# Relayout of the DRAM scratch tensors for the attention queries and attention outputs, with the DMAs that fill and read them

A Trainium2 kernel in Tile, reviewed for correctness before it was run.

## The reference

~~~python
import jax, jax.numpy as jnp
from jax import lax
import numpy as np
D_MODEL = 1024
BATCH = 1
SEQ = 1024
DEPTH = 2
HEAD_DIM = 64
NSA_HEADS = 8
NSA_KV_HEADS = 2
CMP_LEN = 32
CMP_STRIDE = 16
SEL_LEN = 64
SEL_TOPK = 16
NSA_WINDOW = 512
SWA_HEADS = 8
SWA_KV_HEADS = 2
SWA_WINDOW = 128
Q_BLOCK = 128
MLSTM_HEADS = 4
MLSTM_QK_DIM = 128
MLSTM_V_DIM = 256
MLSTM_CHUNK = 64
CONV_WIDTH = 4
FFN_HIDDEN = -(-8 * D_MODEL // (3 * 256)) * 256
RMS_EPS = 1e-6
NEG_INF = -1e30
FORCE_SCORE = 1e9
NSA_REP = NSA_HEADS // NSA_KV_HEADS
SWA_REP = SWA_HEADS // SWA_KV_HEADS
AB_SPLITS = (NSA_HEADS * HEAD_DIM,) + (NSA_KV_HEADS * HEAD_DIM,) * 6 + (NSA_HEADS * 3, SWA_HEADS * HEAD_DIM, SWA_KV_HEADS * HEAD_DIM, SWA_KV_HEADS * HEAD_DIM)
AB_IN = sum(AB_SPLITS)
AB_MIX = (NSA_HEADS + SWA_HEADS) * HEAD_DIM
C_SPLITS = (2 * MLSTM_HEADS * MLSTM_QK_DIM, MLSTM_HEADS * MLSTM_V_DIM, MLSTM_HEADS * MLSTM_V_DIM, MLSTM_HEADS, MLSTM_HEADS)
C_IN = sum(C_SPLITS)
C_MIX = MLSTM_HEADS * MLSTM_V_DIM
kernel_name = 'nsa_swasink_mlstm_hybrid'
def _split(z, sizes):
    idx = np.cumsum(np.array(sizes))[:-1].tolist()
    return jnp.split(z, idx, axis=-1)
def rmsnorm(x, g):
    xf = x.astype(jnp.float32)
    y = xf * lax.rsqrt(jnp.mean(xf * xf, axis=-1, keepdims=True) + RMS_EPS)
    return (y * g.astype(jnp.float32)).astype(x.dtype)
def swiglu(x, wg, wu, wd):
    return (jax.nn.silu(x @ wg) * (x @ wu)) @ wd
def masked_softmax(logits, mask):
    p = jax.nn.softmax(jnp.where(mask, logits, NEG_INF), axis=-1)
    return jnp.where(mask, p, 0.0)
def selection_map(seq):
    nc = (seq - CMP_LEN) // CMP_STRIDE + 1
    ns = seq // SEL_LEN
    cs = np.arange(nc, dtype=np.int32)[:, None] * CMP_STRIDE
    ss = np.arange(ns, dtype=np.int32)[None, :] * SEL_LEN
    return ((cs < ss + SEL_LEN) & (cs + CMP_LEN > ss)).astype(np.float32)
def compress_kv(kv, pos, w1, w2):
    b, t = kv.shape[:2]
    nc = (t - CMP_LEN) // CMP_STRIDE + 1
    idx = np.arange(nc, dtype=np.int32)[:, None] * CMP_STRIDE + np.arange(CMP_LEN, dtype=np.int32)[None, :]
    blk = kv[:, idx] + pos[None, None, :, None, :]
    blk = blk.transpose(0, 3, 1, 2, 4).reshape(b, kv.shape[2], nc, CMP_LEN * HEAD_DIM)
    return jax.nn.silu(blk @ w1) @ w2
def nsa_attention(q, kc, vc, ksel, vsel, kwin, vwin, gates):
    b, t = q.shape[:2]
    nc = kc.shape[2]
    nb = t // Q_BLOCK
    ns = t // SEL_LEN
    topk = min(SEL_TOPK, ns)
    scale = HEAD_DIM ** -0.5
    sel_map = jnp.asarray(selection_map(t))
    cmp_end = jnp.asarray(np.arange(nc, dtype=np.int32) * CMP_STRIDE + CMP_LEN - 1)
    ksb = ksel.reshape(b, ns, SEL_LEN, NSA_KV_HEADS, HEAD_DIM).transpose(0, 3, 1, 2, 4)
    vsb = vsel.reshape(b, ns, SEL_LEN, NSA_KV_HEADS, HEAD_DIM).transpose(0, 3, 1, 2, 4)
    pad = ((0, 0), (NSA_WINDOW, 0), (0, 0), (0, 0))
    kwp = jnp.pad(kwin, pad)
    vwp = jnp.pad(vwin, pad)
    span = NSA_WINDOW + Q_BLOCK
    gather = jax.vmap(jax.vmap(lambda kb, ix: kb[ix]))
    blocks = jnp.arange(ns, dtype=jnp.int32)
    def block(n):
        start = n * Q_BLOCK
        qb = lax.dynamic_slice_in_dim(q, start, Q_BLOCK, axis=1).transpose(0, 2, 3, 1, 4)
        gb = lax.dynamic_slice_in_dim(gates, start, Q_BLOCK, axis=1).transpose(0, 2, 3, 1, 4)
        tq = start + jnp.arange(Q_BLOCK, dtype=jnp.int32)
        s = jnp.einsum('bgrtd,bgcd->bgrtc', qb, kc).astype(jnp.float32) * scale
        p_c = masked_softmax(s, cmp_end[None, :] <= tq[:, None])
        o_c = jnp.einsum('bgrtc,bgcd->bgrtd', p_c.astype(vc.dtype), vc)
        imp = jnp.einsum('bgrtc,cs->bgts', p_c, sel_map)
        cur = tq // SEL_LEN
        valid = blocks[None, :] * SEL_LEN <= tq[:, None]
        forced = (blocks[None, :] == 0) | (blocks[None, :] == cur[:, None]) | (blocks[None, :] == cur[:, None] - 1)
        score = jnp.where(forced, FORCE_SCORE, jnp.where(valid, imp, NEG_INF))
        top_s, top_i = lax.top_k(score, topk)
        kg = gather(ksb, top_i)
        vg = gather(vsb, top_i)
        kpos = top_i[..., None] * SEL_LEN + jnp.arange(SEL_LEN, dtype=jnp.int32)
        m_s = (top_s > NEG_INF * 0.5)[..., None] & (kpos <= tq[:, None, None])
        m_s = m_s.reshape(b, NSA_KV_HEADS, 1, Q_BLOCK, topk * SEL_LEN)
        s = jnp.einsum('bgrtd,bgtkjd->bgrtkj', qb, kg).astype(jnp.float32) * scale
        p_s = masked_softmax(s.reshape(b, NSA_KV_HEADS, NSA_REP, Q_BLOCK, topk * SEL_LEN), m_s)
        o_s = jnp.einsum('bgrtm,bgtmd->bgrtd', p_s.astype(vg.dtype), vg.reshape(b, NSA_KV_HEADS, Q_BLOCK, topk * SEL_LEN, HEAD_DIM))
        kw = lax.dynamic_slice_in_dim(kwp, start, span, axis=1)
        vw = lax.dynamic_slice_in_dim(vwp, start, span, axis=1)
        sp = start - NSA_WINDOW + jnp.arange(span, dtype=jnp.int32)
        m_w = (sp[None, :] >= 0) & (sp[None, :] <= tq[:, None]) & (tq[:, None] - sp[None, :] < NSA_WINDOW)
        s = jnp.einsum('bgrtd,bsgd->bgrts', qb, kw).astype(jnp.float32) * scale
        p_w = masked_softmax(s, m_w)
        o_w = jnp.einsum('bgrts,bsgd->bgrtd', p_w.astype(vw.dtype), vw)
        o = gb[..., 0:1] * o_c + gb[..., 1:2] * o_s + gb[..., 2:3] * o_w
        return o.transpose(0, 3, 1, 2, 4).reshape(b, Q_BLOCK, NSA_HEADS * HEAD_DIM)
    out = lax.map(block, jnp.arange(nb, dtype=jnp.int32))
    return out.transpose(1, 0, 2, 3).reshape(b, t, NSA_HEADS * HEAD_DIM)
def swa_sink_attention(q, k, v, sinks):
    b, t = q.shape[:2]
    nb = t // Q_BLOCK
    span = SWA_WINDOW + Q_BLOCK
    scale = HEAD_DIM ** -0.5
    pad = ((0, 0), (SWA_WINDOW, 0), (0, 0), (0, 0))
    kp = jnp.pad(k, pad)
    vp = jnp.pad(v, pad)
    sink = sinks.astype(jnp.float32).reshape(1, SWA_KV_HEADS, SWA_REP, 1, 1)
    def block(n):
        start = n * Q_BLOCK
        qb = lax.dynamic_slice_in_dim(q, start, Q_BLOCK, axis=1).transpose(0, 2, 3, 1, 4)
        kb = lax.dynamic_slice_in_dim(kp, start, span, axis=1)
        vb = lax.dynamic_slice_in_dim(vp, start, span, axis=1)
        tq = start + jnp.arange(Q_BLOCK, dtype=jnp.int32)
        sp = start - SWA_WINDOW + jnp.arange(span, dtype=jnp.int32)
        mask = (sp[None, :] >= 0) & (sp[None, :] <= tq[:, None]) & (tq[:, None] - sp[None, :] < SWA_WINDOW)
        logits = jnp.where(mask, jnp.einsum('bgrtd,bsgd->bgrts', qb, kb).astype(jnp.float32) * scale, NEG_INF)
        mx = jnp.maximum(logits.max(axis=-1, keepdims=True), sink)
        e = jnp.exp(logits - mx)
        p = e / (e.sum(axis=-1, keepdims=True) + jnp.exp(sink - mx))
        o = jnp.einsum('bgrts,bsgd->bgrtd', p.astype(vb.dtype), vb)
        return o.transpose(0, 3, 1, 2, 4).reshape(b, Q_BLOCK, SWA_HEADS * HEAD_DIM)
    out = lax.map(block, jnp.arange(nb, dtype=jnp.int32))
    return out.transpose(1, 0, 2, 3).reshape(b, t, SWA_HEADS * HEAD_DIM)
def nsa_swa_mixer(h, w_in, gate_bias, pos_k, pos_v, ck_w1, ck_w2, cv_w1, cv_w2, sinks, w_out):
    b, t, _ = h.shape
    qa, kc, vc, ks, vs, kw, vw, g, qb, kb, vb = _split(h @ w_in, AB_SPLITS)
    kv = lambda a: a.reshape(b, t, NSA_KV_HEADS, HEAD_DIM)
    qa = qa.reshape(b, t, NSA_KV_HEADS, NSA_REP, HEAD_DIM)
    kc = compress_kv(kv(kc), pos_k, ck_w1, ck_w2)
    vc = compress_kv(kv(vc), pos_v, cv_w1, cv_w2)
    gates = jax.nn.sigmoid(g + gate_bias).reshape(b, t, NSA_KV_HEADS, NSA_REP, 3)
    o_a = nsa_attention(qa, kc, vc, kv(ks), kv(vs), kv(kw), kv(vw), gates)
    qb = qb.reshape(b, t, SWA_KV_HEADS, SWA_REP, HEAD_DIM)
    kb = kb.reshape(b, t, SWA_KV_HEADS, HEAD_DIM)
    vb = vb.reshape(b, t, SWA_KV_HEADS, HEAD_DIM)
    o_b = swa_sink_attention(qb, kb, vb, sinks)
    return jnp.concatenate([o_a, o_b], axis=-1) @ w_out
def causal_depthwise_conv(x, w, bias):
    ch = x.shape[-1]
    y = lax.conv_general_dilated(x, w[:, None, :].astype(x.dtype), window_strides=(1,), padding=((CONV_WIDTH - 1, 0),), dimension_numbers=('NWC', 'WIO', 'NWC'), feature_group_count=ch)
    return y + bias
def mlstm_chunkwise(q, k, v, logi, logf):
    b, nh, t, dk = q.shape
    dv = v.shape[-1]
    L = MLSTM_CHUNK
    nc = t // L
    def chunks(a):
        return jnp.moveaxis(a.reshape(a.shape[:2] + (nc, L) + a.shape[3:]), 2, 0)
    causal = jnp.tril(jnp.ones((L, L), dtype=bool))
    def step(carry, inp):
        C, n, m = carry
        qc, kc, vc, ic, fc = inp
        bcum = jnp.cumsum(fc, axis=-1)
        a = bcum + m[..., None]
        D = jnp.where(causal, bcum[..., :, None] - bcum[..., None, :] + ic[..., None, :], -jnp.inf)
        mt = jnp.maximum(a, D.max(axis=-1))
        w_inter = jnp.exp(a - mt)
        S = jnp.einsum('bhtd,bhsd->bhts', qc, kc) * jnp.exp(D - mt[..., None])
        num = w_inter[..., None] * jnp.einsum('bhtd,bhdv->bhtv', qc, C) + jnp.einsum('bhts,bhsv->bhtv', S, vc)
        den = w_inter * jnp.einsum('bhtd,bhd->bht', qc, n) + S.sum(axis=-1)
        hc = num / jnp.maximum(jnp.abs(den), jnp.exp(-mt))[..., None]
        bl = bcum[..., -1]
        wl = bl[..., None] - bcum + ic
        m_new = jnp.maximum(bl + m, wl.max(axis=-1))
        decay = jnp.exp(bl + m - m_new)
        w = jnp.exp(wl - m_new[..., None])
        C_new = decay[..., None, None] * C + jnp.einsum('bhs,bhsd,bhsv->bhdv', w, kc, vc)
        n_new = decay[..., None] * n + jnp.einsum('bhs,bhsd->bhd', w, kc)
        return (C_new, n_new, m_new), hc
    init = (jnp.zeros((b, nh, dk, dv), jnp.float32), jnp.zeros((b, nh, dk), jnp.float32), jnp.zeros((b, nh), jnp.float32))
    _, hs = lax.scan(step, init, (chunks(q), chunks(k), chunks(v), chunks(logi), chunks(logf)))
    return jnp.moveaxis(hs, 0, 2).reshape(b, nh, t, dv)
def mlstm_mixer(h, w_in, conv_w, conv_b, igate_bias, fgate_bias, w_out):
    b, t, _ = h.shape
    qk, v, og, ig, fg = _split(h @ w_in, C_SPLITS)
    qk = jax.nn.silu(causal_depthwise_conv(qk, conv_w, conv_b))
    q, k = jnp.split(qk, 2, axis=-1)
    def heads(a, d):
        return a.reshape(b, t, MLSTM_HEADS, d).transpose(0, 2, 1, 3).astype(jnp.float32)
    q = heads(q, MLSTM_QK_DIM)
    k = heads(k, MLSTM_QK_DIM) * (MLSTM_QK_DIM ** -0.5)
    v = heads(v, MLSTM_V_DIM)
    logi = (ig + igate_bias).astype(jnp.float32).transpose(0, 2, 1)
    logf = jax.nn.log_sigmoid((fg + fgate_bias).astype(jnp.float32)).transpose(0, 2, 1)
    hh = mlstm_chunkwise(q, k, v, logi, logf)
    hh = hh.transpose(0, 2, 1, 3).reshape(b, t, C_MIX).astype(h.dtype) * jax.nn.sigmoid(og)
    return hh @ w_out
def setup_inputs(seed: int = 0) -> dict:
    key = jax.random.key(seed)
    ks = jax.random.split(key, 24)
    ne = (DEPTH + 1) // 2
    no = DEPTH // 2
    def nrm(k, shape, scale):
        return jax.random.normal(k, shape, jnp.float32) * scale
    qk_ch = 2 * MLSTM_HEADS * MLSTM_QK_DIM
    return {
        'x': nrm(ks[0], (BATCH, SEQ, D_MODEL), 1.0),
        'norm_mix': 1.0 + nrm(ks[1], (DEPTH, D_MODEL), 0.02),
        'norm_ffn': 1.0 + nrm(ks[2], (DEPTH, D_MODEL), 0.02),
        'ffn_w_gate': nrm(ks[3], (DEPTH, D_MODEL, FFN_HIDDEN), D_MODEL ** -0.5),
        'ffn_w_up': nrm(ks[4], (DEPTH, D_MODEL, FFN_HIDDEN), D_MODEL ** -0.5),
        'ffn_w_down': nrm(ks[5], (DEPTH, FFN_HIDDEN, D_MODEL), FFN_HIDDEN ** -0.5),
        'ab_w_in': nrm(ks[6], (ne, D_MODEL, AB_IN), D_MODEL ** -0.5),
        'ab_gate_bias': nrm(ks[7], (ne, NSA_HEADS * 3), 0.1),
        'nsa_pos_k': nrm(ks[8], (ne, CMP_LEN, HEAD_DIM), 0.1),
        'nsa_pos_v': nrm(ks[9], (ne, CMP_LEN, HEAD_DIM), 0.1),
        'nsa_cmp_k_w1': nrm(ks[10], (ne, CMP_LEN * HEAD_DIM, HEAD_DIM), (CMP_LEN * HEAD_DIM) ** -0.5),
        'nsa_cmp_k_w2': nrm(ks[11], (ne, HEAD_DIM, HEAD_DIM), HEAD_DIM ** -0.5),
        'nsa_cmp_v_w1': nrm(ks[12], (ne, CMP_LEN * HEAD_DIM, HEAD_DIM), (CMP_LEN * HEAD_DIM) ** -0.5),
        'nsa_cmp_v_w2': nrm(ks[13], (ne, HEAD_DIM, HEAD_DIM), HEAD_DIM ** -0.5),
        'swa_sinks': nrm(ks[14], (ne, SWA_HEADS), 0.5),
        'ab_w_out': nrm(ks[15], (ne, AB_MIX, D_MODEL), AB_MIX ** -0.5),
        'c_w_in': nrm(ks[16], (no, D_MODEL, C_IN), D_MODEL ** -0.5),
        'c_conv_w': nrm(ks[17], (no, CONV_WIDTH, qk_ch), CONV_WIDTH ** -0.5),
        'c_conv_b': nrm(ks[18], (no, qk_ch), 0.02),
        'c_igate_bias': nrm(ks[19], (no, MLSTM_HEADS), 0.1),
        'c_fgate_bias': jnp.linspace(3.0, 6.0, MLSTM_HEADS, dtype=jnp.float32)[None, :] + nrm(ks[20], (no, MLSTM_HEADS), 0.1),
        'c_w_out': nrm(ks[21], (no, C_MIX, D_MODEL), C_MIX ** -0.5),
        'final_norm': 1.0 + nrm(ks[22], (D_MODEL,), 0.02),
    }
def reference(x, norm_mix, norm_ffn, ffn_w_gate, ffn_w_up, ffn_w_down, ab_w_in, ab_gate_bias, nsa_pos_k, nsa_pos_v, nsa_cmp_k_w1, nsa_cmp_k_w2, nsa_cmp_v_w1, nsa_cmp_v_w2, swa_sinks, ab_w_out, c_w_in, c_conv_w, c_conv_b, c_igate_bias, c_fgate_bias, c_w_out, final_norm):
    h = x
    for layer in range(DEPTH):
        j = layer // 2
        hn = rmsnorm(h, norm_mix[layer])
        if layer % 2 == 0:
            h = h + nsa_swa_mixer(hn, ab_w_in[j], ab_gate_bias[j], nsa_pos_k[j], nsa_pos_v[j], nsa_cmp_k_w1[j], nsa_cmp_k_w2[j], nsa_cmp_v_w1[j], nsa_cmp_v_w2[j], swa_sinks[j], ab_w_out[j])
        else:
            h = h + mlstm_mixer(hn, c_w_in[j], c_conv_w[j], c_conv_b[j], c_igate_bias[j], c_fgate_bias[j], c_w_out[j])
        h = h + swiglu(rmsnorm(h, norm_ffn[layer]), ffn_w_gate[layer], ffn_w_up[layer], ffn_w_down[layer])
    return rmsnorm(h, final_norm)
_first_inputs = setup_inputs
def setup_inputs(seed=0):
    import zlib
    import numpy as np
    out = dict(_first_inputs(seed))
    spreads = {}
    factors = {'norm_mix': 7.047,
     'ab_gate_bias': 8.0,
     'nsa_pos_k': 8.0,
     'swa_sinks': 33.658,
     'c_conv_b': 64.0,
     'c_igate_bias': 53.377,
     'final_norm': 7.981,
     'norm_ffn': 8.0,
     'nsa_pos_v': 7.565}
    for name, (base, spread) in spreads.items():
        noise = np.random.default_rng([zlib.crc32(name.encode()), seed]).standard_normal(out[name].shape)
        drawn = base * np.exp(spread * noise) if base else spread * noise
        out[name] = __import__('jax').numpy.asarray(drawn.astype(out[name].dtype))
    for name, factor in factors.items():
        out[name] = (out[name] * factor).astype(out[name].dtype)
    return out
_drawn_inputs = setup_inputs
def setup_inputs(seed=0):
    import zlib
    import numpy as np
    out = dict(_drawn_inputs(seed))
    spreads = {}
    factors = {'c_conv_w': 52.318, 'c_conv_b': 64.0, 'c_igate_bias': 41.099, 'final_norm': 7.987}
    for name, (base, spread) in spreads.items():
        noise = np.random.default_rng([zlib.crc32(name.encode()), seed]).standard_normal(out[name].shape)
        drawn = base * np.exp(spread * noise) if base else spread * noise
        out[name] = __import__('jax').numpy.asarray(drawn.astype(out[name].dtype))
    for name, factor in factors.items():
        out[name] = (out[name] * factor).astype(out[name].dtype)
    return out
~~~

## The kernel before

This version passed the check below.

Parts that the change does not touch are left out, as marked.

~~~python
import numpy as np
import concourse.bass as bass
import concourse.tile as tile
from concourse import mybir
from concourse.masks import make_identity
from itertools import chain
F32 = mybir.dt.float32
F32R = mybir.dt.float32r
AF = mybir.ActivationFunctionType
OP = mybir.AluOpType
AX = mybir.AxisListType
PSUM = bass.MemoryType.PSUM
D, T, P, H5 = 1024, 1024, 128, 512
NC = D // P
FFN = 2816
NEG = -1e30
EPS = 1e-6
ORDER = (3, 2, 1, 0)
PAGES = {"x": 32, "h": 16, "k": 20, "w": 10, "q": 8}
PAGE = 516
OX = (("k", "k"), ("k", "q"), ("k", "x"), ("k", "x"))
class Net:
    def __init__(self, tc, a, out):
        self.tc, self.nc, self.a, self.out = tc, tc.nc, a, out
    def page(self, tag, name, dt=F32, w=H5):
        n = PAGES[tag]
        t = self.pg.tile([P, H5 if tag in "xh" else PAGE], dt, name=name, tag=tag, bufs=n)
        return t[:, :w]
    def acc(self, name="acc"):
        return self.ps.tile([P, H5], F32, name=name, tag="acc", bufs=3)
    def tmp_ps(self, name="tp"):
        return self.ps.tile([P, H5], F32, name=name, tag="tp", bufs=3)
    def setup(self, ctx):
        tc, nc = self.tc, self.nc
        self.cst = ctx.enter_context(tc.tile_pool(name="cst", bufs=1))
        self.wp = ctx.enter_context(tc.tile_pool(name="wp", bufs=2))
        self.pg = ctx.enter_context(tc.tile_pool(name="pg", bufs=1))
        self.sm = ctx.enter_context(tc.tile_pool(name="sm", bufs=4))
        self.ps = ctx.enter_context(tc.tile_pool(name="ps", bufs=4, space=PSUM))
        self.dr = ctx.enter_context(tc.tile_pool(name="dr", bufs=1, space=bass.MemoryType.DRAM))
    def consts(self):
        nc, a = self.nc, self.a
        self.ident = self.cst.tile([P, P], F32, name="ident")
        make_identity(nc, self.ident)
        self.identr = self.cst.tile([P, P], F32R, name="identr")
        nc.vector.tensor_copy(self.identr, self.ident)
        self.ones = self.cst.tile([P, P], F32, name="ones")
        nc.vector.memset(self.ones, 1.0)
        self.eps = self.cst.tile([P, 1], F32, name="eps")
# ... lines 50 to 52 left out
        rows = self.wp.tile([80, P], F32, name="vrows", tag="vrows", bufs=1)
        at = 0
        self.col = {}
        for name, ap, n in vecs:
            nc.sync.dma_start(rows[at:at + n], self.flat(ap).rearrange("(r p) -> r p", p=P))
            self.col[name] = at
            at += n
        p = self.tmp_ps()
        nc.tensor.transpose(p[:, :80], rows, self.ident[:80, :80])
        self.vec = self.cst.tile([P, 80], F32, name="vec")
# ... lines 63 to 87 left out
    def load_w(self, src, kc, width=256):
        nc = self.nc
        st = self.wp.tile([P, 8, 256], F32, name="ws", tag="ws")
        nc.sync.dma_start(st[:, :kc, :width], src.rearrange("(k p) n -> p k n", p=P))
        return [st[:, :kc, i:min(i + P, width)] for i in range(0, width, P)]
    def split_w(self, st, pool=False):
        nc = self.nc
        kc, n = st.shape[1], st.shape[2]
        w = self.wp.tile([P, 2, 8, P], F32R, name="whl", tag="whl")
# ... lines 97 to 112 left out
    def load_narrow(self, cols, width):
        nc = self.nc
        st = self.wp.tile([P, 8, 256], F32, name="ws", tag="ws")
        nc.vector.memset(st[:, :, :width], 0.0)
        for src, c in cols:
            nc.sync.dma_start(st[:, :, c:c + src.shape[1]], src.rearrange("(k p) n -> p k n", p=P))
        w = self.wp.tile([P, 2, 8, P], F32R, name="whl", tag="whl")
        hi = w[:, 0, :, 0:width]
# ... lines 121 to 156 left out
    def square(self, h, hf):
        nc = self.nc
        if self.sq[hf] is None:
            self.sq[hf] = self.cst.tile([P, H5], F32, name="sqa", tag=f"rb{hf}", bufs=1)
# ... lines 161 to 167 left out
    def rb(self, hf):
        if self.rbs[hf] is None:
            nc = self.nc
            p = self.ps.tile([P, H5], F32, name="nrm", tag="ts", bufs=3)
            nc.tensor.matmul(p, self.ones, self.sq[hf], start=True, stop=True)
            m = self.page("w", "rm", w=H5)
            nc.vector.tensor_scalar(m, p, 1.0 / D, EPS, op0=OP.mult, op1=OP.add)
            r0 = self.page("w", "r0", w=H5)
            nc.scalar.activation(r0, m, AF.Ln)
            nc.scalar.activation(r0, r0, AF.Exp, scale=-0.5)
            nc.vector.tensor_mul(m, m, r0)
            nc.vector.scalar_tensor_tensor(m, m, -0.5, r0, op0=OP.mult, op1=OP.mult)
            rb = self.rbs[hf] = self.cst.tile([P, H5], F32, name="rb", tag=f"rb{hf}", bufs=1)
            nc.vector.scalar_tensor_tensor(rb, m, 1.5, r0, op0=OP.add, op1=OP.mult)
        return self.rbs[hf]
    def times_r(self, out, ps, hf, scale=1.0):
# ... lines 184 to 188 left out
    def loads(self):
# ... lines 190 to 192 left out
        def load(hf, i):
            for j in range(4):
                t = self.xt[hf, i, j] = self.page("k", "xt", w=H5)
                nc.sync.dma_start(t, x[hf * H5 + j * P:hf * H5 + (j + 1) * P, i * H5:(i + 1) * H5])
        load(0, 0)
        self.consts()
        st = self.wp.tile([P, 8, 256], F32, name="ws", tag="ws")
        self.w_first = [st[:, :, i * P:(i + 1) * P] for i in range(2)]
        for i in range(2):
            if i:
                load(0, 1)
            nc.sync.dma_start(self.w_first[i], a["ab_w_in"][0][:, 512 + i * P:640 + i * P].rearrange("(k p) n -> p k n", p=P))
        load(1, 0)
        load(1, 1)
    def begin(self):
        nc, xt = self.nc, self.xt
        self.spill = self.dr.tile([NC, P, T], F32, name="spill")
        self.xs = [[None] * NC for _ in range(2)]
        self.rbs = []
        for hf in range(2):
            ss = self.sm.tile([P, 4, 2], F32, name="ss", bufs=1)
            for c in range(NC):
                p = self.tmp_ps()
                for j in range(4):
                    nc.tensor.transpose(p[:, j * P:(j + 1) * P], xt[hf, c // 4, j][:, c % 4 * P:(c % 4 + 1) * P], self.ident)
                h = self.page("h", "h0")
                self.hi_copy(h, p, ("act", "act", "dve")[c % 3])
                nc.sync.dma_start(self.spill[c][:, hf * H5:(hf + 1) * H5], h)
                self.norm_parts(h, hf, c, "nm", 0)
            for j in range(4):
                for i in range(2):
                    nc.scalar.activation(self.page("w", "sqx", w=H5), xt[hf, i, j], AF.Square, accum_out=ss[:, j, i:i + 1])
            r = self.sm.tile([P, 2, 4], F32, name="r1", bufs=1)
# ... lines 226 to 232 left out
            rb = self.cst.tile([P, H5], F32, name="rb", tag=f"rb{hf}", bufs=1)
            nc.scalar.copy(rb, p)
            self.rbs.append(rb)
    def attn_consts(self):
        nc, a = self.nc, self.a
        self.mk = self.at.tile([P, 5, P], F32R, name="mk")
        mk = self.mk.bitcast(F32)
        nc.vector.memset(mk, 0.0)
        nc.gpsimd.affine_select(self.mk[:, 0], mk[:, 0], [[1, P]], OP.is_gt, NEG, base=0, channel_multiplier=-1)
        nc.gpsimd.affine_select(self.mk[:, 4], mk[:, 4], [[-1, P]], OP.is_ge, NEG, base=0, channel_multiplier=1)
        self.mkc = self.at.tile([P, 184], F32R, name="mkc")
        mkc = self.mkc.bitcast(F32)
        nc.vector.memset(mkc, 0.0)
        nc.gpsimd.affine_select(self.mkc, mkc, [[-16, 184]], OP.is_ge, NEG, base=56 * 16 - 31, channel_multiplier=1)
        self.mk8 = self.at.tile([24, 4], F32, name="mk8")
        nc.vector.memset(self.mk8, 0.0)
        for k in range(6):
            nc.gpsimd.affine_select(self.mk8, self.mk8, [[-1, 4]], OP.not_equal, 1.0, base=-4 * k,
                                    channel_multiplier=1)
        self.pat = self.at.tile([P, 3], F32, name="pat")
        nc.vector.memset(self.pat, 1.0)
        nc.gpsimd.affine_select(self.pat, self.pat, [[-8, 3]], OP.is_ge, 0.0, base=-64, channel_multiplier=1)
        nc.gpsimd.affine_select(self.pat, self.pat, [[8, 3]], OP.is_ge, 0.0, base=71, channel_multiplier=-1)
        self.sink = self.at.tile([P, 8], F32, name="sink")
        s = a["swa_sinks"]
        nc.sync.dma_start(self.sink, bass.AP(tensor=s.tensor, offset=s.offset, ap=[[0, P], [1, 8]]))
        self.gbias = self.at.tile([24, 1], F32, name="gbias")
        nc.sync.dma_start(self.gbias, self.flat(a["ab_gate_bias"]).rearrange("(p o) -> p o", o=1))
        self.lg = self.at.tile([P, 8, 24], F32, name="lg")
    def build_k(self, kf, br, hf):
        nc = self.nc
        for g in range(2):
            ka = self.page("h" if br < 2 else "x", "ka", F32R)
            kb = self.page("h" if br < 2 else "x", "kb", F32R)
            s = slice(64 * g, 64 * g + 64)
            self.hi_copy(ka[0:64], kf[s], "pool")
            self.hi_copy(ka[64:128], kf[s], "act")
            self.lo_sub(kb[0:64], kf[s], ka[s])
            i = br + 1 if br < 2 else 0
            nc.scalar.copy(kb[64:88], self.pat[64:88, i:i + 1].to_broadcast([24, H5]))
            self.K[br, g, hf] = (ka, kb)
    def build_v(self, vf, br, hf):
        nc = self.nc
        p = self.tmp_ps()
        for j in range(4):
            nc.tensor.transpose(p[:, j * P:(j + 1) * P], vf[:, j * P:(j + 1) * P], self.ident)
        pv = p.rearrange("p (j g d) -> p j g d", j=4, g=2)
        for g in range(2):
            vt = self.page("k" if br < 2 else "x", "vt", F32R)[:, :H5]
            vv = vt.rearrange("p (j h d) -> p j h d", j=4, h=2)
            nc.scalar.copy(vv[:, :, 0], pv[:, :, g])
            nc.vector.tensor_tensor(vv[:, :, 1], pv[:, :, g], vv[:, :, 0].bitcast(F32), op=OP.subtract)
            self.V[br, g, hf] = vt
    def ab_in(self):
        nc, a = self.nc, self.a
        w_in = a["ab_w_in"][0]
        self.K, self.V = {}, {}
        self.qs = self.dr.tile([2, 8, 2, 64, T], F32, name="qs")
        self.kvs = {}
        QA, KC, VC, KS, VS, KW, VW, G, QB, KB, VB = (0, 512, 640, 768, 896, 1024, 1152, 1280, 1304, 1816, 1944)
        def q_tile(kind, mt):
            def f(ps, hf):
                q = self.page("w", "qf")
                self.times_r(q, ps, hf, 0.125)
                qh, ql = self.parts(q, "w", "act")
                for i, t in enumerate((qh, ql)):
                    nc.sync.dma_start(self.qs[kind, 2 * mt:2 * mt + 2, i, :, hf * H5:(hf + 1) * H5], t.bitcast(F32))
            return f
        def k_tile(br):
            def f(ps, hf):
                kf = self.page("w", "kf")
                self.times_r(kf, ps, hf)
                self.build_k(kf, br, hf)
            return f
        def v_tile(br):
            def f(ps, hf):
                vf = self.page("w", "vf")
                self.times_r(vf, ps, hf)
                self.build_v(vf, br, hf)
            return f
        def c_tile(kv):
            def f(ps, hf):
                for g in range(2):
                    if hf == 0:
                        self.kvs[kv, g] = self.page("k", "kvs")
                    s = slice(64 * g, 64 * g + 64)
                    for q in range(2):
                        nc.vector.tensor_tensor(self.kvs[kv, g][64 * q:64 * q + 64, hf * 256:(hf + 1) * 256],
                                                ps[s, q::2], self.rb(hf)[s, q::2], op=OP.mult)
                if hf:
                    self.compress(kv)
            return f
        def g_part():
            w = self.load_narrow([(w_in[:, G:G + 24], 0)], 32)
            for hf in range(2):
                z = self.page("w", "gz")[0:24]
                self.narrow(w, hf, z, 24, self.page("w", "gz2")[0:24])
                nc.vector.tensor_scalar(z, z, self.gbias, None, op0=OP.add)
                self.log_sigmoid(z, z)
                p = self.tmp_ps()
                for j in range(4):
                    nc.tensor.transpose(p[:, j * 24:j * 24 + 24], z[:, j * P:(j + 1) * P], self.ident[:24, :24])
                nc.vector.tensor_copy(self.lg[:, hf * 4:hf * 4 + 4].rearrange("p a b -> p (a b)"), p[:, :96])
                yield
        def part(c0, fs):
            ws = self.w_first if c0 == KC else self.load_w(w_in[:, c0:c0 + 256], NC)
            order = [(0, 0), (1, 0), (0, 1), (1, 1)] if c0 == KC else [(0, 0), (0, 1), (1, 0), (1, 1)]
            sw = {}
            for i, hf in order:
                if i not in sw:
                    sw[i] = self.split_w(ws[i], pool=c0 != KC)
                ps = self.acc()
                self.product(ps, sw[i], self.xs[hf])
                fs[i](ps, hf)
                yield
        first = [(KC, [c_tile(0), c_tile(1)]), (QA, [q_tile(0, 0), q_tile(0, 1)]),
                 (KS, [k_tile(0), v_tile(0)]), (KW, [k_tile(1), v_tile(1)])]
        second = [(QA + 256, [q_tile(0, 2), q_tile(0, 3)]), (QB, [q_tile(1, 0), q_tile(1, 1)]),
                  (QB + 256, [q_tile(1, 2), q_tile(1, 3)]), (KB, [k_tile(2), v_tile(2)])]
        first, second = [[part(*x) for x in xs] for xs in (first, second)]
        return chain(*first, g_part()), chain(*second)
    def log_sigmoid(self, out, z):
        nc = self.nc
        n = z.shape[0]
# ... lines 357 to 361 left out
    def compress(self, kv):
# ... lines 363 to 365 left out
        for i in range(2):
            nc.sync.dma_start(w1[i], a["nsa_cmp_k_w1" if kv == 0 else "nsa_cmp_v_w1"][0][1024 * i:1024 * i + 1024]
                              .rearrange("(i q) e -> q i e", q=P))
        w1 = [w1[i // 8][:, i % 8] for i in range(16)]
        w2 = self.at.tile([64, 64], F32, name="cw2", tag=f"cw2{kv}")
        nc.sync.dma_start(w2, a["nsa_cmp_k_w2" if kv == 0 else "nsa_cmp_v_w2"][0])
        pos = self.page("w", "pos")[0:16, 0:P]
        nc.sync.dma_start(pos, a["nsa_pos_k" if kv == 0 else "nsa_pos_v"][0].rearrange("(i q) d -> i (q d)", q=2))
        pp = self.tmp_ps()
        nc.tensor.transpose(pp[:, :16], pos, self.ident[:16, :16])
        post = self.at.tile([P, 16], F32, name="post", tag=f"post{kv}")
# ... lines 377 to 380 left out
        bias = self.at.tile([64, 1], F32, name="cbias", tag=f"cbias{kv}")
        nc.vector.tensor_copy(bias, ps[:64, 128:129])
        for g in range(2):
# ... lines 384 to 387 left out
            s = self.page("w", "cs")[0:64, 0:nb]
            self.last_silu = nc.scalar.activation(s, ps[:64, :nb], AF.Silu, bias=bias)
            po = self.tmp_ps()
            if kv == 0:
                nc.tensor.matmul(po[:64, :nb], w2, s, start=True, stop=True)
                ka = self.at.tile([P, P], F32R, name=f"kac{g}")
                kb = self.at.tile([P, P], F32R, name=f"kbc{g}")
                nc.vector.memset(ka.bitcast(F32), 0.0)
                nc.vector.memset(kb.bitcast(F32), 0.0)
                nc.scalar.copy(ka[0:64, :nb], po[:64, :nb])
                nc.scalar.copy(ka[64:128, :nb], po[:64, :nb])
                nc.vector.tensor_tensor(kb[0:64, :nb], po[:64, :nb], ka[0:64, :nb].bitcast(F32), op=OP.subtract)
                nc.scalar.copy(kb[64:88], self.pat[64:88, 0:1].to_broadcast([24, P]))
                self.Kc[g] = (ka, kb)
            else:
                nc.tensor.matmul(po[:nb, :64], s, w2, start=True, stop=True)
                vt = self.at.tile([P, P], F32R, name=f"vtc{g}")
                nc.vector.memset(vt.bitcast(F32), 0.0)
                nc.scalar.copy(vt[:nb, 0:64], po[:nb, :64])
                nc.vector.tensor_tensor(vt[:nb, 64:128], po[:nb, :64], vt[:nb, 0:64].bitcast(F32), op=OP.subtract)
                self.Vc[g] = vt
    def scores_stats(self, qa, qb, parts, width, mask, nm, ls):
        nc = self.nc
        for r in range(4):
            p = self.ps.tile([P, H5], F32, name="sps", tag="ts", bufs=3)
            at = 0
            for ka, kb in parts:
                n = ka.shape[1]
                nc.tensor.matmul(p[:, at:at + n], qa[:, r * P:(r + 1) * P], ka, start=True, stop=False,
                                 skip_group_check=True)
                nc.tensor.matmul(p[:, at:at + n], qb[0:88, r * P:(r + 1) * P], kb[0:88], start=False, stop=True,
                                 skip_group_check=True)
                at += n
            s = p[:, :at]
            if mask is None:
                nc.vector.tensor_reduce(nm[:, r:r + 1], s, AX.X, OP.max, negate=True)
                sign = 1.0
            else:
                sv = s.rearrange("p (a b) -> p a b", a=mask.shape[1]) if len(mask.shape) == 3 else s
                nc.vector.tensor_tensor_reduce(sv, sv, mask, -1.0, 1e20, OP.add, OP.min, nm[:, r:r + 1])
                sign = -1.0
            nc.scalar.activation(s, s, AF.Exp, bias=nm[:, r:r + 1], scale=sign, accum_out=ls[:, r:r + 1])
    def key_parts(self, br, g, lo, hi):
        out = []
        while lo <= hi:
            hf = lo // 4
            e = min(hi, hf * 4 + 3)
            ka, kb = self.K[br, g, hf]
            s = slice((lo % 4) * P, (e % 4 + 1) * P)
            out.append((ka[:, s], kb[:, s]))
            lo = e + 1
        return out
    def block(self, kind, g, n, big):
        nc = self.nc
        hf, nn = divmod(n, 4)
        qa = self.page("q", "qa", F32R)
        qb = self.page("q", "qb", F32R)
        src = self.qs[kind, 4 * g:4 * g + 4, :, :, n * P:(n + 1) * P]
        nc.sync.dma_start(qa.bitcast(F32).rearrange("p (r q) -> p r q", r=4), src.rearrange("r i d q -> (i d) r q"))
        nc.sync.dma_start(qb[0:64].bitcast(F32).rearrange("p (r q) -> p r q", r=4),
                          src[:, 0].rearrange("r d q -> d r q"))
        nc.gpsimd.memset(qb[64:128].bitcast(F32), 0.0)
        yield
        mk = self.mk.bitcast(F32).rearrange("p a b -> p (a b)")
        if kind == 0:
            st = self.sm.tile([P, 2, 2, 12], F32, name="st")
            nm, ls = st[:, 0], st[:, 1]
            two = n >= 4
            self.scores_stats(qa, qb, [(self.Kc[g][0][:, :64], self.Kc[g][1][:, :64])], 64,
                              self.mkc.bitcast(F32)[:, 56 - 8 * n:120 - 8 * n], nm[:, 0, 0:4], ls[:, 0, 0:4])
            if two:
                nc.vector.memset(nm[:, 1, 0:4], 1e20)
                nc.vector.memset(ls[:, 1, 0:4], 0.0)
            for br in range(2):
                c = slice(4 + 4 * br, 8 + 4 * br)
                first = 0 if br == 0 else max(0, n - 4)
                if two:
                    w = (4 - first) * P
                    self.scores_stats(qa, qb, self.key_parts(br, g, first, 3), w,
                                      None if br == 0 else mk[:, 0:w], nm[:, 0, c], ls[:, 0, c])
                    w = (n - 3) * P
                    self.scores_stats(qa, qb, self.key_parts(br, g, 4, n), w,
                                      mk[:, 640 - w:640], nm[:, 1, c], ls[:, 1, c])
                else:
                    w = (n + 1) * P
                    self.scores_stats(qa, qb, self.key_parts(br, g, 0, n), w,
                                      mk[:, 640 - w:640], nm[:, 0, c], ls[:, 0, c])
            yield
            nb = 12
            sm = self.sm.tile([P, 4, 12], F32, name="stc")
            if two:
                m = sm[:, 0]
                nc.vector.tensor_tensor(m, nm[:, 0], nm[:, 1], op=OP.min)
                d = sm[:, 2:4]
                nc.vector.tensor_tensor(d, m[:, None, :].to_broadcast([P, 2, 12]), nm, op=OP.subtract)
                nc.scalar.activation(d, d, AF.Exp)
                nc.vector.tensor_mul(d, d, ls)
                l = sm[:, 1]
                nc.vector.tensor_add(l, d[:, 0], d[:, 1])
            else:
                m, l = nm[:, 0], ls[:, 0]
            lc = sm[:, 2]
            nc.vector.tensor_scalar(lc, l, 0.5, None, op0=OP.max)
            nc.scalar.activation(lc, lc, AF.Ln)
            nc.vector.tensor_sub(lc, m, lc)
            gate = self.lg[:, n, g * 12:(g + 1) * 12].rearrange("p (r b) -> p b r", b=3)
            cc = sm[:, 3]
            nc.vector.tensor_tensor(cc.rearrange("p (b r) -> p b r", b=3), lc.rearrange("p (b r) -> p b r", b=3),
                                    gate, op=OP.add)
        else:
            nb = 4
            st = self.sm.tile([P, 2, 4], F32, name="stb")
            nm, ls = st[:, 0], st[:, 1]
            first = max(0, n - 1)
            w = (n - first + 1) * P
            m3 = self.mk.bitcast(F32)
            self.scores_stats(qa, qb, self.key_parts(2, g, first, n), w, m3[:, 0:5:4] if n else m3[:, 4], nm, ls)
            yield
            sm = self.sm.tile([P, 4, 4], F32, name="stcb")
# ... lines 507 to 510 left out
            nc.vector.tensor_sub(d[:, 0], m, nm)
            nc.vector.tensor_add(d[:, 1], m, sink)
            nc.scalar.activation(d, d, AF.Exp)
            nc.vector.tensor_mul(d[:, 0], d[:, 0], ls)
            nc.vector.tensor_add(d[:, 0], d[:, 0], d[:, 1])
            nc.scalar.activation(d[:, 0], d[:, 0], AF.Ln)
            cc = sm[:, 3]
            nc.vector.tensor_sub(cc, m, d[:, 0])
        rows = 2 * nb
        ct = self.sm.tile([P, 24], F32R, name="ct")
        cv = ct[:, :rows].rearrange("p (b h r) -> p b h r", h=2, r=4)
        ccv = cc.rearrange("p (b r) -> p b r", r=4)
        nc.vector.tensor_copy(cv[:, :, 0], ccv)
        nc.vector.tensor_tensor(cv[:, :, 1], ccv, cv[:, :, 0].bitcast(F32), op=OP.subtract)
        p = self.tmp_ps("cps")
        nc.tensor.transpose(p[:rows, :P], ct[:, :rows].bitcast(F32), self.ident)
        nc.vector.tensor_tensor(qb[64:64 + rows].rearrange("p (r q) -> p r q", r=4),
                                p[:rows, None, :P].to_broadcast([rows, 4, P]), self.mk8[:rows, :, None].to_broadcast([rows, 4, P]),
                                op=OP.mult)
        yield
        todo = []
        if kind == 0:
            todo.append((self.Kc[g][0], self.Kc[g][1], self.Vc[g], self.mkc[:, 56 - 8 * n:184 - 8 * n]))
            for br in range(2):
                first = 0 if br == 0 else max(0, n - 4)
                for j in range(first, n + 1):
                    edge = br == 1 and j == n - 4
                    m = self.mk[:, 4] if j == n else self.mk[:, 0] if edge else None
                    ka, kb = self.K[br, g, j // 4]
                    s = slice((j % 4) * P, (j % 4 + 1) * P)
                    todo.append((ka[:, s], kb[:, s], self.V[br, g, j // 4][:, s], m))
        else:
            for j in range(max(0, n - 1), n + 1):
                ka, kb = self.K[2, g, j // 4]
                s = slice((j % 4) * P, (j % 4 + 1) * P)
                todo.append((ka[:, s], kb[:, s], self.V[2, g, j // 4][:, s],
                             self.mk[:, 4] if j == n else self.mk[:, 0]))
        po = self.acc("po")
        idb = self.identr[:, None, :].to_broadcast([P, 4, P])
        for i, (ka, kb, vt, m) in enumerate(todo):
            sp = self.tmp_ps("st")
            nc.tensor.matmul(sp, ka, qa, start=True, stop=False)
            nc.tensor.matmul(sp, kb[0:88], qb[0:88], start=False, stop=m is None)
            if m is not None:
                nc.tensor.matmul(sp.rearrange("p (r q) -> p r q", r=4), m, idb, start=False, stop=True)
            e = self.page(big, "e")
            nc.scalar.activation(e, sp, AF.Exp)
            eh, el = self.parts(e, big, ("act", "dve", "dve")[i % 3])
            nc.tensor.matmul(po, vt, eh, start=(i == 0), stop=False)
            nc.tensor.matmul(po, vt, el, start=False, stop=(i == len(todo) - 1))
        c = self.page("w", "oc")
        nc.scalar.copy(c, po)
        t = self.page("w", "ot")
        o = self.page("w", "o", F32R)
        self.hi_copy(o[0:64], c[0:64], "pool")
        nc.gpsimd.tensor_tensor(t[64:128], c[0:64], o[0:64].bitcast(F32), op=OP.subtract)
        nc.gpsimd.tensor_tensor(o[64:128], c[64:128], t[64:128], op=OP.add)
        h0 = kind * 8 + 4 * g
        nc.sync.dma_start(self.os[h0:h0 + 4, :, :, n * P:(n + 1) * P].rearrange("r i d q -> (i d) r q"),
                          o.bitcast(F32).rearrange("p (r q) -> p r q", r=4))
    def blocks(self, todo):
        live = [None] * 4
        for b in list(todo) + [None] * 3:
            live = [self.block(*b) if b else None] + live[:3]
            for i in ORDER:
                if live[i]:
                    next(live[i], None)
            yield
    def mixer_ab(self):
        nc, tc = self.nc, self.tc
        self.Kc, self.Vc = {}, {}
        with tc.tile_pool(name="at", bufs=1) as self.at:
            self.attn_consts()
            self.os = self.dr.tile([16, 2, 64, T], F32, name="os")
            first, second = self.ab_in()
            for _ in first:
                pass
            with tc.issue_after(self.last_silu.ins):
                nc.scalar.preload_act_table_set("natural_log_exp_and_others")
            todo = [(0, g, n, "k") for g in range(2) for n in range(8)]
            todo += [(1, g, n, "k") for n in range(8) for g in range(2)]
            out = self.ab_out(0, "x")
            for i, _ in enumerate(self.blocks(todo)):
                next(second if i < 19 else out, None)
            for _ in out:
                pass
        self.norm_begin()
        for _ in self.ab_out(1, "k"):
            pass
        self.norm_end()
    def ab_out(self, part, tag):
        nc = self.nc
        w_out = self.a["ab_w_out"][0]
        xs = [[], []]
        for hf in range(2):
            for c in range(4 * part, 4 * part + 4):
                xs[hf].append([])
                for i in range(2):
                    t = self.page(tag, "oh", F32R, w=H5)
                    nc.sync.dma_start(t.bitcast(F32), self.os[2 * c:2 * c + 2, i, :, hf * H5:(hf + 1) * H5])
                    xs[hf][-1].append(t)
        if part == 0:
            self.h = [[None] * NC for _ in range(2)]
        for c2 in range(4):
            ws = self.load_w(w_out[H5 * part:H5 * part + H5, c2 * 256:(c2 + 1) * 256], 4)
            ws = [self.split_w(w, pool=part == 0) for w in ws]
            for hf in range(2):
                for i, w in enumerate(ws):
                    c = c2 * 2 + i
                    if part == 0:
                        h = self.h[hf][c] = self.page("h", "h")
                        nc.sync.dma_start(h, self.spill[c][:, hf * H5:(hf + 1) * H5])
                    h = self.h[hf][c]
                    ps = self.acc()
                    self.product(ps, w, xs[hf])
                    nc.vector.tensor_add(h, h, ps)
                    if part:
                        self.norm_chunk(h, hf, c, "nf", 0)
                    yield
    def mix_out(self, w_out, layer, xs):
        nc = self.nc
        self.norm_begin()
        self.h = [[None] * NC for _ in range(2)]
        for c2 in range(4):
            ws = self.load_w(w_out[:, c2 * 256:(c2 + 1) * 256], NC)
            for i, w in enumerate(ws):
                c = c2 * 2 + i
                w = self.split_w(w)
                for hf in range(2):
                    h = self.page("h", "h")
                    nc.sync.dma_start(h, self.spill[c][:, hf * H5:(hf + 1) * H5])
                    ps = self.acc()
                    self.product(ps, w, xs[hf])
                    nc.vector.tensor_add(h, h, ps)
                    self.h[hf][c] = h
                    self.norm_chunk(h, hf, c, "nf", layer)
        self.norm_end()
    def ffn(self, layer, last):
        nc, a = self.nc, self.a
        wg, wu, wd = (a[f"ffn_w_{n}"][layer] for n in ("gate", "up", "down"))
        xs = self.xs
        self.hg = {}
        groups = [(i, min(i + 4, 22)) for i in range(0, 22, 4)] if last else [(max(i, 0), i + 4) for i in range(-2, 22, 4)]
        for c0, c1 in groups:
            hid = {}
            for m in range(c0, c1, 2):
                wgs = self.load_w(wg[:, m * P:(m + 2) * P], NC)
                wus = self.load_w(wu[:, m * P:(m + 2) * P], NC)
                for i in range(2):
                    wgi, wui = self.split_w(wgs[i]), self.split_w(wus[i])
                    for hf in range(2):
                        pg = self.acc("pg")
                        self.product(pg, wgi, xs[hf])
                        self.rb(hf)
                        pu = self.acc("pu")
                        self.product(pu, wui, xs[hf])
                        g = self.page("w", "g")
# ... lines 668 to 681 left out
            for c2 in range(4):
                ws = self.load_w(wd[c0 * P:c1 * P, c2 * 256:(c2 + 1) * 256], c1 - c0)
                for i, w in enumerate(ws):
                    c = c2 * 2 + i
                    w = self.split_w(w)
                    for hf in range(2):
# ... lines 688 to 691 left out
                        if final:
                            nc.sync.dma_start(self.spill[c][:, hf * H5:(hf + 1) * H5], h)
                            self.norm_chunk(h, hf, c, "nm", layer + 1)
            if last and c1 == 20:
                self.transpose_h()
        self.norm_end()
    def transpose_h(self):
# ... lines 699 to 710 left out
        for i in range(2):
            nc.sync.dma_start(self.fin[i], bass.AP(tensor=f.tensor, offset=f.offset + i * H5, ap=[[0, P], [1, H5]]))
    def finish(self, wd, c0, hid):
        nc = self.nc
        st = self.wp.tile([P, 8, 256], F32, name="ws", tag="ws").rearrange("p (k a) b -> p k (a b)", k=2)
        nc.sync.dma_start(st, wd[c0 * P:(c0 + 2) * P, :].rearrange("(k p) n -> p k n", p=P))
        ws = []
        for k in range(2):
            w = self.wp.tile([P, 2, 8, P], F32R, name="whl", tag="whl").rearrange("p i k n -> p i (k n)")
# ... lines 720 to 722 left out
        for n in range(8):
            hf, s = n // 4, slice(n % 4 * P, (n % 4 + 1) * P)
            ss = self.sm.tile([P, 4], F32, name="fs", bufs=2)
# ... lines 726 to 738 left out
            for i in range(2):
# ... lines 740 to 742 left out
                else:
                    nc.scalar.activation(h, h, AF.Copy, scale=ss[:, 3:4])
                    nc.gpsimd.tensor_tensor(h, h, self.fin[i], op=OP.mult)
                nc.sync.dma_start(self.out[0, n * P:(n + 1) * P, i * H5:(i + 1) * H5], h)
    def mixer_c(self):
        with self.tc.tile_pool(name="ml", bufs=1) as self.ml:
            self.c_body()
        self.mix_out(self.a["c_w_out"][0], 1, self.ox)
    def c_gates(self):
# ... lines 752 to 754 left out
        ml = lambda shape, name: self.ml.tile(shape, F32, name=name)
        bias = ml([32, 2], "gb")
        for i, name in enumerate(("c_igate_bias", "c_fgate_bias")):
            b = a[name]
            for h in range(4):
                nc.sync.dma_start(bias[8 * h:8 * h + 8, i:i + 1],
                                  bass.AP(tensor=b.tensor, offset=b.offset + h, ap=[[0, 8], [1, 1]]))
        z = ml([32, 2, P], "z")
        for hf in range(2):
            g = self.page("w", "gt")[0:36]
            self.narrow(w, hf, g, 36, self.page("w", "gt2")[0:36])
            for i in range(2):
                for h in range(4):
                    r = 32 * i + h
                    nc.sync.dma_start(z[8 * h + 4 * hf:8 * h + 4 * hf + 4, i],
                                      g[r:r + 1].rearrange("o (c t) -> o c t", c=4))
        yield
# ... lines 772 to 820 left out
        self.Md = self.dr.tile([32, P], F32, name="Md")
        nc.sync.dma_start(self.Md, M)
        yield
    def c_body(self):
# ... lines 825 to 842 left out
    def c_in(self, h):
        nc = self.nc
        w_in = self.a["c_w_in"][0]
        st = self.wp.tile([P, 8, 256], F32, name="ws", tag="ws")
        for i in range(2):
            nc.sync.dma_start(st[:, :, i * P:(i + 1) * P],
                              w_in[:, H5 * i + h * P:H5 * i + (h + 1) * P].rearrange("(k p) n -> p k n", p=P))
        for i in range(2):
# ... lines 851 to 893 left out
    def c_rec(self, h):
        nc = self.nc
        C = self.page("q", "C", w=257)
        for hf in range(2):
            e = self.page("w", "e", w=H5)
            r = 8 * h + 4 * hf
            m = self.Md[r:r + 4]
            nc.sync.dma_start(e, bass.AP(tensor=m.tensor, offset=m.offset, ap=[[0, P], [1, H5]]))
            for j in range(4):
                s = slice(j * P, (j + 1) * P)
# ... lines 904 to 920 left out
            for j in range(4):
# ... lines 922 to 927 left out
                pn = self.ps.tile([P, H5], F32, name="pn", tag="ts", bufs=3)[:, :257]
                nc.tensor.matmul(pn, e[:, s], va, start=True, stop=True)
                if n:
                    pi = self.ps.tile([P, H5], F32, name="pi", tag="ts", bufs=3)[:, :257]
# ... lines 932 to 943 left out
                den = self.sm.tile([P, 2], F32, name="den")
# ... lines 945 to 984 left out
_INS = ["x", "norm_mix", "norm_ffn", "ffn_w_gate", "ffn_w_up", "ffn_w_down", "ab_w_in", "ab_gate_bias", "nsa_pos_k",
        "nsa_pos_v", "nsa_cmp_k_w1", "nsa_cmp_k_w2", "nsa_cmp_v_w1", "nsa_cmp_v_w2", "swa_sinks", "ab_w_out", "c_w_in",
        "c_conv_w", "c_conv_b", "c_igate_bias", "c_fgate_bias", "c_w_out", "final_norm"]
def kernel(**inputs):
# ... lines 989 to 992 left out
    for name in _INS:
        x = np.ascontiguousarray(inputs[name])
        arrays[f"in_{name}"] = x
        args[name] = nc.dram_tensor(f"in_{name}", x.shape, mybir.dt.from_np(x.dtype), kind="ExternalInput").ap()
    out = nc.dram_tensor("out", (1, T, D), F32, kind="ExternalOutput").ap()
# ... lines 998 to 1002 left out
~~~

## The change

The query scratch `qs` and the attention-output scratch `os` become planes of plain rows: one plane for the high parts, one for the low parts, with row index head*64+d. A 128-row projection tile is then stored, and a 128-row output operand loaded, as one plain two-dimensional block. The per-block gathers and scatters are issued per 64-partition half with the view `"(r d) q -> d r q"`. On-chip layouts and arithmetic stay as they were.

~~~diff
--- before.py
+++ after.py
@@ -286,18 +286,18 @@
     def ab_in(self):
         nc, a = self.nc, self.a
         w_in = a["ab_w_in"][0]
         self.K, self.V = {}, {}
-        self.qs = self.dr.tile([2, 8, 2, 64, T], F32, name="qs")
+        self.qs = self.dr.tile([2, 2, H5, T], F32, name="qs")
         self.kvs = {}
         QA, KC, VC, KS, VS, KW, VW, G, QB, KB, VB = (0, 512, 640, 768, 896, 1024, 1152, 1280, 1304, 1816, 1944)
         def q_tile(kind, mt):
             def f(ps, hf):
                 q = self.page("w", "qf")
                 self.times_r(q, ps, hf, 0.125)
                 qh, ql = self.parts(q, "w", "act")
                 for i, t in enumerate((qh, ql)):
-                    nc.sync.dma_start(self.qs[kind, 2 * mt:2 * mt + 2, i, :, hf * H5:(hf + 1) * H5], t.bitcast(F32))
+                    nc.sync.dma_start(self.qs[kind, i, mt * P:(mt + 1) * P, hf * H5:(hf + 1) * H5], t.bitcast(F32))
             return f
         def k_tile(br):
             def f(ps, hf):
                 kf = self.page("w", "kf")
@@ -441,12 +441,11 @@
         nc = self.nc
         hf, nn = divmod(n, 4)
         qa = self.page("q", "qa", F32R)
         qb = self.page("q", "qb", F32R)
-        src = self.qs[kind, 4 * g:4 * g + 4, :, :, n * P:(n + 1) * P]
-        nc.sync.dma_start(qa.bitcast(F32).rearrange("p (r q) -> p r q", r=4), src.rearrange("r i d q -> (i d) r q"))
-        nc.sync.dma_start(qb[0:64].bitcast(F32).rearrange("p (r q) -> p r q", r=4),
-                          src[:, 0].rearrange("r d q -> d r q"))
+        for i, t in ((0, qa[0:64]), (1, qa[64:128]), (0, qb[0:64])):
+            nc.sync.dma_start(t.bitcast(F32).rearrange("d (r q) -> d r q", r=4),
+                              self.qs[kind, i, 256 * g:256 * g + 256, n * P:(n + 1) * P].rearrange("(r d) q -> d r q", d=64))
         nc.gpsimd.memset(qb[64:128].bitcast(F32), 0.0)
         yield
         mk = self.mk.bitcast(F32).rearrange("p a b -> p (a b)")
         if kind == 0:
@@ -564,11 +563,12 @@
         o = self.page("w", "o", F32R)
         self.hi_copy(o[0:64], c[0:64], "pool")
         nc.gpsimd.tensor_tensor(t[64:128], c[0:64], o[0:64].bitcast(F32), op=OP.subtract)
         nc.gpsimd.tensor_tensor(o[64:128], c[64:128], t[64:128], op=OP.add)
-        h0 = kind * 8 + 4 * g
-        nc.sync.dma_start(self.os[h0:h0 + 4, :, :, n * P:(n + 1) * P].rearrange("r i d q -> (i d) r q"),
-                          o.bitcast(F32).rearrange("p (r q) -> p r q", r=4))
+        r0 = (kind * 8 + 4 * g) * 64
+        for i in range(2):
+            nc.sync.dma_start(self.os[i, r0:r0 + 256, n * P:(n + 1) * P].rearrange("(r d) q -> d r q", d=64),
+                              o[64 * i:64 * i + 64].bitcast(F32).rearrange("d (r q) -> d r q", r=4))
     def blocks(self, todo):
         live = [None] * 4
         for b in list(todo) + [None] * 3:
             live = [self.block(*b) if b else None] + live[:3]
@@ -580,9 +580,9 @@
         nc, tc = self.nc, self.tc
         self.Kc, self.Vc = {}, {}
         with tc.tile_pool(name="at", bufs=1) as self.at:
             self.attn_consts()
-            self.os = self.dr.tile([16, 2, 64, T], F32, name="os")
+            self.os = self.dr.tile([2, 1024, T], F32, name="os")
             first, second = self.ab_in()
             for _ in first:
                 pass
             with tc.issue_after(self.last_silu.ins):
@@ -606,9 +606,9 @@
             for c in range(4 * part, 4 * part + 4):
                 xs[hf].append([])
                 for i in range(2):
                     t = self.page(tag, "oh", F32R, w=H5)
-                    nc.sync.dma_start(t.bitcast(F32), self.os[2 * c:2 * c + 2, i, :, hf * H5:(hf + 1) * H5])
+                    nc.sync.dma_start(t.bitcast(F32), self.os[i, c * P:(c + 1) * P, hf * H5:(hf + 1) * H5])
                     xs[hf][-1].append(t)
         if part == 0:
             self.h = [[None] * NC for _ in range(2)]
         for c2 in range(4):
~~~

## The check

The check is the build for the chip, then a run in the instruction-level simulator with its race detector on. The run must end, and the outputs must be finite and agree with the reference within bounds. The ways it can end:

A. it passes
B. a data race: two accesses to the same memory (SBUF, PSUM or DRAM) that nothing orders, a PSUM bank conflict among them
C. a semaphore race: a wait that different increments can meet, or an increment or clear that is not ordered with a wait and can change what the wait sees
D. deadlock or hang: instructions wait on each other for ever, whether the build finds the cycle, the simulator stops, or the run times out
E. NaN or inf turns up in an output or on the way
F. wrong values: finite, but they differ from the reference by more than the check allows
G. a read of memory that was never written or still holds another tile's data, or an access out of bounds
H. the build refuses the kernel: no space, an operand or instruction that the hardware rules do not allow, or a check of the builder such as low-precision accumulation
I. the chip stops the program with an error

## The review, before the run

**Query scratch, index map.** `q_tile` writes `self.qs[kind, i, mt * P:(mt + 1) * P, ...]`. Partition p of tile mt is head 2*mt + p//64, d = p%64, so its row is 128*mt + p = 64*head + d. `block` reads rows `256 * g:256 * g + 256` and splits them as `"(r d) q -> d r q", d=64`. That gives row 256g + 64r + d, which is head 4g + r and matches the old `4 * g:4 * g + 4`. For g=1, r=3, d=63 the row is 511, the last of H5=512.

**Halves.** The old `"r i d q -> (i d) r q"` put high parts on partitions 0-63 and low parts on 64-127. The tuple `(0, qa[0:64]), (1, qa[64:128]), (0, qb[0:64])` does the same and repeats the high part in `qb`. All 128 rows of `qa` are written before the score matmuls read them. `qb[64:128]` is still zeroed by the GpSimd memset.

**Output scratch.** `r0 = (kind * 8 + 4 * g) * 64` reaches at most 12*64 = 768, so the last row is 1023 of 1024. `o[64 * i:64 * i + 64]` sends high parts to plane 0 and low parts to plane 1. `ab_out` reads `self.os[i, c * P:(c + 1) * P, ...]`, which is heads 2c and 2c+1, as before. Every `os` element is covered: 2 kinds, 2 groups, 8 column blocks, 2 planes.

**Shapes.** Each gather or scatter is [64, 4, 128] on both sides, with 512-byte runs. The row split has strides 64T and T, which is legal on a row slice. Partitions stay in dim 0 on the SBUF side. The plain stores and loads are now [128, 512] on both sides. The dtype is still F32 through `bitcast(F32)`, so no DMA casts.

**Order of DRAM accesses.** Tile derives the waits from writes that precede reads in program order.
- Group 0 of kind 0 is written in `first`.
- `second` writes group 1 in its first 4 steps, and block 8 is the first to read it.
- `second` writes QB in steps 4-11, and block 16 is the first to read kind 1.
- Block 15 runs its last stage at step 18, and `out` first runs at i=19.

Writers of `os` are disjoint by plane, row group and column block. Rows 0-511 (kind 0) do not meet rows 512-1023 (kind 1), so `ab_out(0)` does not touch what kind 1 blocks write.

**Slots.** The first writes to tag `q` are still `qa` then `qb`. When block j loads, block j-3 has finished under `ORDER = (3, 2, 1, 0)`. Three live blocks use 6 of 8 pages, and a block still draining fills the other 2. Page `o` is freed after two DMA reads instead of one. No new tile exists, and both DRAM tensors keep their sizes (2*2*512*T and 2*1024*T). SBUF and PSUM use is unchanged, and so is the `bufs=3` declared for each of the tags `acc`, `tp` and `ts`.

**Semaphores.** There are no hand-written waits. The extra DMAs per block (3 loads for 2, 2 stores for 1) get generated waits. Each DMA of `o` depends on the GpSimd writes of its half.

**Names.** The loop variables `i` and `t` in `block` are rebound before later use. `src` and `h0` have no remaining use in the visible code.

**Numerics.** The same bits reach the same partitions, so results should not move.

**Least trusted place.** The overlap test between strided DRAM views deserves the least trust: a [64 by T, 4 by 64T, 128] scatter against a [128 by T, 512] load in `ab_out`. The old views interleaved in the same way, with a head step of 128T, and passed. The second doubt is a schedule shift from the extra transfers on the sync queue. No new circular wait appears, because those loads depend only on older blocks and on earlier stores.

Chances: A 0.93, B 0.02, C 0.003, D 0.017, E 0.003, F 0.01, G 0.005, H 0.01, I 0.002.

Forecast: A

## The result

The version passed the check. It also gave the right result on a Trainium2 chip.

## Which parts matter

Each of these was run through the same check:

- the change without its part at lines 299 to 299 (from `nc.sync.dma_start(self.qs[kind, 2 * mt:2 * mt + 2, i, :, hf * H5:(hf +`) of the kernel before: was refused by the build ("IndexError: too many indices for AP: access pattern is 4-dimensional, but 5 were indexed /   line 981, in run: self.mixer_ab() /   line 586, in mixer_ab: for _ in first:")
- the change without its part at lines 445 to 448 (from `src = self.qs[kind, 4 * g:4 * g + 4, :, :, n * P:(n + 1) * P]`) of the kernel before: was refused by the build ("IndexError: too many indices for AP: access pattern is 4-dimensional, but 5 were indexed /   line 982, in run: self.mixer_ab() /   line 594, in mixer_ab: for i, _ in enumerate(self.blocks(todo)):")
- the change without its part at lines 568 to 570 (from `h0 = kind * 8 + 4 * g`) of the kernel before: was refused by the build ("IndexError: too many indices for AP: access pattern is 3-dimensional, but 4 were indexed /   line 980, in run: self.mixer_ab() /   line 592, in mixer_ab: for i, _ in enumerate(self.blocks(todo)):")

## Why

The change is a renaming of addresses in two DRAM scratch tensors. It holds because every writer and every reader of each tensor moved to the same map, and because no read was moved ahead of its write in code order.

**The query map.** The tile store goes to `self.qs[kind, i, mt * P:(mt + 1) * P, ...]`, so partition p of tile mt lands on row 128*mt + p, which is 64*head + d. The gather takes `256 * g:256 * g + 256` and `"(r d) q -> d r q"` with `d=64`, so it reads row 256*g + 64*r + d, which is head 4*g + r. Writing `(d r)` there keeps every shape legal and mixes the four heads of a group (not run). The first two dimensions of `qs` are both 2, so swapping `kind` and `i` in one place only passes any shape check. Block 0 would then load its low half from a plane of kind 1 that nothing has written yet (not run).

**The halves.** In the old layout `i` stepped 64*T and `d` stepped T, so `(i d)` was one run of 128 rows. Now the planes of `qs` lie 512*T apart and those of `os` 1024*T apart, so one partition step cannot cover both. The code issues one DMA per half instead. One half that matters is `(0, qb[0:64])`. `kb[0:64]` holds the low part of the keys and must meet the high part of the queries. Plane 1 there would drop that cross term and leave finite but less exact scores (not run). Swapping the two halves of `qa` would matter little, since `ka[0:64]` and `ka[64:128]` are both filled from `kf[s]`.

**The output map.** `r0 = (kind * 8 + 4 * g) * 64` peaks at 768, so the last row is 1023 of 1024. Without the factor 64, most rows would stay unwritten and `ab_out` would read them (not run). `o[64 * i:64 * i + 64]` puts the high part in plane 0 and the low part in plane 1, and `ab_out` reads both with `self.os[i, c * P:(c + 1) * P, ...]`.

**Order.** In code order, the stores for group 1 come at i = 0 to 3 and block 8 loads at step 8. The stores for kind 1 come at i = 4 to 11 and block 16 loads at step 16. Block 15 scatters at step 18 and `out` first runs at i = 19. Reads follow writes, so Tile can derive the waits. Had `out` started at i = 17 or earlier, it would have loaded rows not yet scattered (not run); at i = 18 the scatter of block 15 already comes before it in code order.

**Slots.** The tag `q` still takes `qa` then `qb`, with three live blocks and one draining in 8 pages. `o` has two DMA readers instead of one. No tile was added.

**The runs with a part left out.** Putting back the old query store or the old gather gives `IndexError: too many indices for AP: access pattern is 4-dimensional, but 5 were indexed`. Putting back the old output scatter gives the same error with 3 and 4. These runs show that the parts belong together and that the build catches too many indices for the rank. They say nothing of a wrong index at the right rank. No run shows the two allocations or the load in `ab_out` left out.

The evidence does not settle how finely the dependency tracking compares strided DRAM views, only that what it emitted here was enough. It says nothing of speed.

## On a chip

This version also gave the right result on a Trainium2 chip. On silicon a DRAM read after a DRAM write needs a wait between them: the Trainium skill's "DMA: Bandwidth & Descriptors" says two DMAs through the same queue are not ordered, and that only the full completion count shows the data has landed. Here that rests on the generated waits, which are not shown.

## The review in hindsight

The forecast was right. The deciding step was the index map worked out from both ends: store row 128*mt + p equals 64*head + d, and gather row 256g + 64r + d is head 4g + r, with the last rows 511 and 1023 checked against the sizes. The second was the count of generator steps, which places the reads of `qs`, and the reads of `os` by `ab_out(0)`, behind their writes in code order.

The least trusted place, overlap between strided DRAM views, was closed only by likeness to the old layout ("interleaved in the same way"). That is an argument, not a proof, and the run is what settled it for this kernel.

One thing could have been added: why the transfers had to be split. The review checks that the three-entry tuple reproduces the old `(i d)` placement, but not that the new plane distance makes the merged view impossible, nor that `qb` is a half where the wrong plane would do damage. Neither gap affects the verdict.

## What to carry to other kernels

When a scratch tensor changes layout, write the flat row of one element as the writer computes it and as each reader computes it, and check the last row against the size. The build refused three half-converted versions because the rank differed; a wrong index at the right rank raises no such error, so dimensions of equal size, such as kind and part here, deserve a separate look. Where a write and a later read meet in DRAM, find the step at which each is issued and check that the read waits for the write's completion, since sharing a DMA queue does not order them.
